# A change to a kernel

A Trainium2 kernel in raw Bass. Each change is traced through the code before it is run; then its result is given, and at the end why.

## The inputs

From the reference program:

~~~python
D_MODEL = 1024
BATCH = 1
SEQ = 512
DEPTH = 1
D_MIX = D_MODEL
ATTN_HEADS = 8
HEAD_DIM = 64
D_ATTN = ATTN_HEADS * HEAD_DIM
CONV_GROUPS = 8
D_CONV = D_MIX - D_ATTN
CONV_WIDTH = 3
IDX_HEADS = 8
IDX_DIM = 64
MAX_TOPK = 256
Q_BLOCK = 128
PEER_HEADS = 8
PEER_KEYS = 128
PEER_EXPERTS = PEER_KEYS * PEER_KEYS
PEER_HALF = 128
PEER_QDIM = 2 * PEER_HALF
PEER_TOPK = 16
EPS = 1e-6
SPLITS = [D_ATTN, D_ATTN, D_ATTN, D_CONV, D_CONV, D_CONV, IDX_HEADS * IDX_DIM, IDX_DIM, IDX_HEADS]
D_IN = sum(SPLITS)
CHUNK = 64
A_HEADS = 8
A_HEAD_DIM = 64
A_WIDTH = A_HEADS * A_HEAD_DIM
A_LEFT_CHUNKS = 8
A_BAND = (A_LEFT_CHUNKS + 1) * CHUNK
A_REL_CLIP = 256
A_N_REL = (CHUNK - 1) + A_REL_CLIP + 1
B_HEADS = 4
B_HEAD_DIM = 128
B_WIDTH = B_HEADS * B_HEAD_DIM
B_CONV = 4
C_WINDOWS = (2, 4, 8, 16)
C_GROUPS = 4
C_GROUP_DIM = 128
C_WIDTH = C_GROUPS * C_GROUP_DIM
N_BRANCH = 3
D_IN_2 = 3 * A_WIDTH + 4 * B_WIDTH + 2 * B_HEADS + C_WIDTH + N_BRANCH * D_MODEL
MOE_GROUPS = 4
def setup_inputs(seed=0):
    out = dict(first_inputs(seed))
    for name, value in second_inputs(seed + 1).items():
        if name != "x":
            out[name + "_2"] = value
    for name, value in third_inputs(seed + 2).items():
        if name != "x":
            out[name + "_3"] = value
    return out
def setup_inputs(seed=0):
    import zlib
    import numpy as np
    out = dict(_drawn_inputs(seed))
    spreads = {}
    factors = {'q_norm_w': 4.012,
     'k_norm_w': 4.426,
     'conv_b': 3.709,
     'gdn_dt_bias_2': 5.288,
     'norm_gain_3': 8.0,
     'w_in_3': 5.509,
     'b_forget_3': 8.0,
     'fox_qk_gain_3': 8.0,
     'moba_qk_gain_3': 8.0,
     'swa_qk_gain_3': 8.0,
     'sinks_3': 64.0,
     'w_out_3': 5.464,
     'rel_bias_3': 8.0}
    for name, (base, spread) in spreads.items():
        noise = np.random.default_rng([zlib.crc32(name.encode()), seed]).standard_normal(out[name].shape)
        drawn = base * np.exp(spread * noise) if base else spread * noise
        out[name] = __import__('jax').numpy.asarray(drawn.astype(out[name].dtype))
    for name, factor in factors.items():
        out[name] = (out[name] * factor).astype(out[name].dtype)
    return out
~~~

## The kernel

This version passes the check below. Parts that the changes do not touch are left out, as marked.

~~~python
import math
from contextlib import ExitStack
import numpy as np
import concourse.bass as bass
from concourse import mybir
ALU = mybir.AluOpType
ACT = mybir.ActivationFunctionType
AX = mybir.AxisListType.X
F32 = mybir.dt.float32
U32 = mybir.dt.uint32
I32 = mybir.dt.int32
F32R = mybir.dt.float32r
P = 128
L = 512
NT = L // P
D = 1024
KD = D // P
# ... lines 18 to 34 left out
    def sem(self, name):
        s = self.nc.alloc_semaphore(f"{self.tag}_{name}")
        self.sems.append(s)
        return s
# ... lines 39 to 45 left out
        self.eng, self.sem, self.n = eng, sem, 0
# ... lines 47 to 55 left out
def tile(t):
    return slice(t * P, (t + 1) * P)
# ... lines 58 to 79 left out
def two_parts(st, name, shape):
    return st.sb(name + "_high", shape, F32R), st.sb(name + "_low", shape, F32R)
HEADS, HD = 8, 64
DA = HEADS * HD
TOPK = 128
PH, PK, PT = 8, 128, 16
TAKEN = -3e38
# ... lines 87 to 99 stand in the diff
        v = st.sb("v", [P, 2, PT])
        ix = st.sb("ix", [P, 2, PT], U32)
        ixf = st.sb("ixf", [P, 2, PT])
        combo = st.sb("combo", [P, PT * PT])
        ts = st.sb("ts", [P, 2, PT])
        pos = st.sb("pos", [P, PT], U32)
        part = st.sb("part", [P, 2, PT], U32)
        partf = st.sb("partf", [P, 2, PT])
        pick = st.sb("pick", [P, 2, PT, PT])
        ef = st.sb("ef", [P, 2, PT])
        shift = st.sb("shift", [P, 2, PT])
        z = st.sb("z", [P, 1])
        uv = st.sb("uv", [P, R, 2, D])
        act_in = st.sb("act_in", [P, 2, PT])
# ... lines 114 to 120 stand in the diff
        uv_in = [st.sem(f"uv_in{i}") for i in range(R)]
        dotted, gelued, softened, weighed = st.sem("dotted"), st.sem("gelued"), st.sem("softened"), st.sem("weighed")
# ... lines 123 to 140 stand in the diff
            def _(pool):
                for g in range(G):
                    pool.wait_ge(chosen, g + 1)
                    for n in range(g * PT, (g + 1) * PT):
                        side, i = of_head(n)
                        if n >= R:
                            pool.wait_ge(added, n - R + 1)
                        pool.indirect_dma_start(uv[:, n % R, :, :].rearrange("p a d -> p (a d)"), None, A["peer_uv"],
                                                bass.IndirectOffsetOnAxis(ap=experts[:, side, i:i + 1], axis=0))\
# ... lines 150 to 168 stand in the diff
                        mm = nc.tensor.matmul(banks[h % 4][:, tile(j)], pqT[:, 2 * h + j, tile(0)], skT[:, 2 * h + j, :],
                                              start=True, stop=True)
                    mm.then_inc(scored, 1)
                def later_scores(t):
                    for b in range(4):
                        pe.wait_ge(moved, b + 5 if t == 1 else PH + 4 * (t - 2) + b + 1)
                        for j in range(4):
                            mm = nc.tensor.matmul(banks[b][:, tile(j)], pqT[:, 4 * b + j, tile(t)],
                                                  skT[:, 4 * b + j, :], start=True, stop=True)
                        mm.then_inc(scored, 1)
                def add_row(n):
                    t, m = place(n)
                    pe.wait_ge(diagonal, n + 1)
                    pe.wait_ge(uv_in[n % R], 16 * (n // R + 1))
                    for j in range(2):
# ... lines 184 to 202 stand in the diff
                        later_scores(1)
                for t in range(1, NT):
                    if t >= 2:
                        pe.wait_ge(stored, 2 * (t - 1))
# ... lines 207 to 211 left out
            def _(act):
                def scores(t):
                    if t >= 2:
                        act.wait_ge(used, PH * (t - 1))
                    for b in range(4):
                        act.wait_ge(scored, PH + 4 * (t - 1) + b + 1)
                        nc.scalar.activation(s[:, t % 2, 4 * b:4 * b + 4, :], banks[b][:, :]
                                             .rearrange("p (j k) -> p j k", j=4), ACT.Copy).then_inc(moved, 1)
                def exponentials(g):
# ... lines 221 to 264 stand in the diff
                    if h == 5 and 1 <= t < NT - 1:
                        scores(t + 1)
            @block.vector
            def _(dve):
# ... lines 269 to 284 left out
                def keys(g):
                    t, h = divmod(g, PH)
                    dve.wait_ge(moved, PH + 4 * (t - 1) + h // 2 + 1 if t else h + 1)
                    yield from top16([(s[:, t % 2, 2 * h + a, :], v[:, a, :], ix[:, a, :]) for a in range(2)])
                    chain.step(nc.vector.tensor_copy(ixf[:, :, :], ix[:, :, :]))
                    nc.vector.tensor_tensor(combo[:, :].rearrange("p (i j) -> p i j", i=PT),
                                            v[:, 0, :].unsqueeze(2).broadcast_to([P, PT, PT]),
                                            v[:, 1, :].unsqueeze(1).broadcast_to([P, PT, PT]),
# ... lines 293 to 301 left out
                    for a in range(2):
                        chain.step(nc.vector.tensor_tensor(
                            pick[:, a], partf[:, a, :].unsqueeze(2).broadcast_to([P, PT, PT]),
                            C["iota16"].unsqueeze(1).broadcast_to([P, PT, PT]), ALU.is_equal))
                        yield
                    chain.join()
                    for a in range(2):
                        chain.step(nc.vector.tensor_tensor(
                            pick[:, a], pick[:, a], ixf[:, a, :].unsqueeze(1).broadcast_to([P, PT, PT]), ALU.mult))
# ... lines 311 to 314 left out
                    chain(nc.vector.scalar_tensor_tensor(ef[:, 0], ef[:, 0], float(PK), ef[:, 1], ALU.mult, ALU.add))
# ... lines 316 to 323 left out
                def softmax(g):
                    dve.wait_ge(exped, g + 1)
                    chain(nc.vector.reduce_sum(z[:, 0:1], shift[:, g % 2, :], AX))
                    chain(nc.vector.reciprocal(z[:, :], z[:, :]))
                    nc.vector.tensor_scalar(weights[:, g % 2, :], shift[:, g % 2, :], z[:, 0:1], None, ALU.mult)\
# ... lines 329 to 336 stand in the diff
                def dot(n):
                    t, m = place(n)
                    side, i = of_head(n)
                    dve.wait_ge(uv_in[n % R], 16 * (n // R + 1))
                    nc.vector.tensor_tensor_reduce(uv[:, n % R, 0, :], uv[:, n % R, 0, :], h2[:, t, :], 1.0, 0.0,
                                                   ALU.mult, ALU.add, act_in[:, side, i:i + 1]).then_inc(dotted, 1)
                def collect(t):
                    dve.wait_ge(added, (t + 1) * E)
                    for j in range(2):
                        nc.vector.tensor_copy(out[:, t, j * BANK:(j + 1) * BANK], acc[t % 2][j][:, :])\
# ... lines 347 to 352 left out
                def finish(steps):
                    for _ in steps:
                        pass
                finish(keys(0))
                for g in range(G):
                    t, h = divmod(g, PH)
                    coming = keys(g + 1) if g + 1 < G else iter(())
                    for i in range(PT):
                        n = g * PT + i
# ... lines 362 to 369 stand in the diff
                    if h == 2 and t:
                        collect(t - 1)
                    if t == NT - 1 and 3 <= h < 3 + NT - 1:
                        if h == 3:
# ... lines 374 to 380 stand in the diff
                    chain.step(nc.vector.tensor_tensor(out[:, NT - 1, side], acc[(NT - 1) % 2][j][:, :], gate_row[:, side], ALU.mult))
                chain.join()
                chain(nc.vector.tensor_tensor(x[:, NT - 1, :], x[:, NT - 1, :], out[:, NT - 1, :], ALU.add))
def first_mixer(nc, A, C, x, gate2):
    W = A["w_in"]
    KB = 1024
    with Stage(nc, "firsts") as st:
        arena = Arena(nc, st, 175 * KB)
# ... lines 389 to 396 left out
        h2 = arena.at(0, "h2", [P, NT, D])
        mod = arena.at(16 * KB, "mod", [P, 4, D])
        RAW = 3
        raw = arena.at(32 * KB, "raw", [P, RAW, 1024])
# ... lines 401 to 405 left out
        h2T = arena.at(72 * KB, "h2T", [P, KD, L])
# ... lines 407 to 432 left out
        pieces, starts, ends, now = [], [], [], 0.0
        for part, period in plan:
            now += {"2": 18.0, "0": 26.0}.get(part_of(part), 0.0)
# ... lines 436 to 445 left out
        big, mid, spare, side = ([st.ps(f"{n}{i}") for i in range(2)] for n in ("acc", "mid", "spare", "side"))
        all_banks = (*big, *mid, *spare, *side)
        half0_banks, half1_banks = (*side, *big), (*mid, *spare)
        loaded = [st.sem(f"w_loaded{i}") for i in range(RAW)]
        high_done, low_done, bank_done = st.sem("w_high"), st.sem("w_low"), st.sem("bank_done")
        part_used, out_done = st.sem("part_used"), st.sem("out_done")
# ... lines 452 to 460 left out
        def wait_used(eng, p):
# ... lines 462 to 466 left out
            else:
                eng.wait_ge(out_done, 4)
# ... lines 469 to 489 left out
        def loads(sp_queue):
            yield -500.0
            sp_queue.dma_start(c_col[:, :], A["c_col"]).then_inc(c_in, 16)
            for n in range(8):
# ... lines 494 to 496 left out
                if n == 0:
                    sp_queue.dma_start(norm_row[:, :], A["norm1_w"].broadcast_to([P, D])).then_inc(rows_in, 16)
                    sp_queue.dma_start(mod1[:, :, :], A["b_ada"][:, 0:2 * D].rearrange("o (a n) -> o a n", a=2)
                                       .broadcast_to([P, 2, D])).then_inc(rows_in, 16)
                if 1 <= n <= 4:
                    sp_queue.dma_start(x[:, n - 1, :], A["x"][tile(n - 1), :]).then_inc(x_in[n - 1], 16)
            sp_queue.dma_start(C["all"], A["consts"]).then_inc(consts_in, 16)
            yield -60.0
            for dst, name in ((cw[:, :, :], "conv_w_col"), (cb[:, :], "conv_b_col"), (cgain[:, :], "conv_norm_col"),
                              (again[:, :], "attn_norm_col"), (qk_gain[:, :], "qk_norm_cols")):
                sp_queue.dma_start(dst, A[name]).then_inc(small_in, 16)
            for i, r in enumerate((2, 4, 3, 5)):
                sp_queue.dma_start(mod[:, i, :], A["b_ada"][:, r * D:(r + 1) * D].broadcast_to([P, D])).then_inc(mod_in, 16)
            yield 20.0
            sp_queue.wait_ge(rows_normed, NT)
            sp_queue.dma_start(norm_row[:, :], A["norm2_w"].broadcast_to([P, D])).then_inc(norm2_in, 16)
        def ada_in(sp_queue):
            for q in range(8 * (N_ADA - 4)):
                yield ada_key(q - 2) + 1.0
                if q >= 2:
                    sp_queue.wait_ge(ada_used, q - 1)
                j, k = 4 + q // 8, q % 8
                sp_queue.dma_start(ada_raw[:, q % 2, :], A["w_ada"][tile(k), column(j)]).then_inc(ada2_in[q % 2], 16)
            yield ada_key(8 * (N_ADA - 4)) + 8.0
            sp_queue.wait_ge(ada_out, N_ADA)
            sp_queue.dma_start(gate2, mod[0:1, 3, :]).then_inc(gate2_out, 16)
        def ada_tensor(pe):
# ... lines 524 to 534 left out
            for j in range(4, N_ADA):
# ... lines 536 to 542 left out
                nc.tensor.matmul(side[j % 2][:, :], C["ones"], ada_acc(j), start=True, stop=True).then_inc(ada_done, 1)
# ... lines 544 to 637 left out
        def weights_in(sp_queue):
            for p, piece in enumerate(pieces):
                yield -90.0 if p < RAW else starts[p - RAW] + 0.3 if p < HALF1 else split_key(p - RAW) + 2.0
                if p >= RAW:
                    sp_queue.wait_ge(low_done, p - RAW + 1)
                dst = raw[:, p % RAW, 0:piece["kb"] * piece["w"]].rearrange("p (k n) -> p k n", k=piece["kb"])
                sp_queue.dma_start(dst, piece["src"].rearrange("(k p) n -> p k n", p=P)).then_inc(loaded[p % RAW], 16)
# ... lines 645 to 653 left out
        def rounded(act):
            for p, piece in enumerate(pieces):
# ... lines 656 to 669 left out
                nc.scalar.activation(parts_of(p)[0], raw[:, p % RAW, 0:size], ACT.Copy).then_inc(high_done, 1)
        def rests(dve):
            for p, piece in enumerate(pieces):
# ... lines 673 to 676 left out
                nc.vector.tensor_tensor(wl, raw[:, p % RAW, 0:size], wh.bitcast(F32), ALU.subtract).then_inc(low_done, 1)
        def products(pe):
            for p, piece in enumerate(pieces[:HALF1]):
                name, m = piece["group"]
                yield starts[p]
                pe.wait_ge(low_done, p + 1)
# ... lines 683 to 686 left out
                if name == "out":
# ... lines 688 to 693 left out
                    for t in range(NT):
# ... lines 695 to 702 left out
                        if m == 3:
                            mm.then_inc(out_done, 1)
# ... lines 705 to 717 left out
            for t in range(NT):
                yield starts[HALF1] + 5.6 * t
                if t == 0:
                    pe.wait_ge(y_rooted, NT)
                    pe.wait_ge(scaled, n_works)
                    pe.wait_ge(low_done, len(pieces))
# ... lines 724 to 732 left out
                mm.then_inc(out_done, 1)
# ... lines 734 to 901 left out
        at = done_key("k", 3) + 19.0
# ... lines 903 to 1105 left out
        def spare_vector(dve):
# ... lines 1107 to 1113 left out
            for key, _, what, i in sorted(later):
# ... lines 1115 to 1141 left out
                else:
                    dve.wait_ge(y_normed, i + 1)
                    for b in range(4):
                        dve.wait_ge(y_high, 4 * i + b + 1)
                        nc.vector.scalar_tensor_tensor(yT[1][:, b, tile(i)], yr[:, b, tile(i)], again[:, b:b + 1],
                                                       yT[0][:, b, tile(i)].bitcast(F32), ALU.mult, ALU.subtract)\
# ... lines 1148 to 1153 stand in the diff
            return ends[HALF1 - 1] - 4.2 + 1.4 * t + 0.2
        def half1_key(t):
            return starts[HALF1] + 5.6 * (t + 1)
        def closed_vector(dve):
# ... lines 1158 to 1162 left out
            for key, what, t in sorted(later):
                yield key
                if what < 2:
                    n = NT * what + t
                    part = slice(BANK * what, BANK * what + BANK)
                    dve.wait_ge(out_done, n + 1)
# ... lines 1169 to 1178 left out
                elif what == 3:
# ... lines 1180 to 1182 left out
                    chain(nc.vector.scalar_tensor_tensor(h2[:, t, :], x[:, t, :], roots[:, t:t + 1], mod[:, 1, :], ALU.mult,
                                                         ALU.mult))
                    nc.vector.tensor_tensor(h2[:, t, :], h2[:, t, :], mod[:, 2, :], ALU.add).then_inc(h2_ready, 1)
                else:
                    dve.wait_ge(h2_turned, t + 1)
                    nc.vector.tensor_copy(h2T[turned_part(NT - 1, 1)], four(half0_banks[t % 4])).then_inc(h2_last, 1)
        def closed_scalar(act):
# ... lines 1190 to 1195 left out
            for key, what, t in sorted(later):
# ... lines 1197 to 1208 left out
                else:
# ... lines 1210 to 1212 left out
                    nc.scalar.activation(h2T[turned_part(t, half)], four(half0_banks[n % 4]), ACT.Copy).then_inc(h2_moved, 1)
        def closed_tensor(pe):
            for n in range(2 * NT):
# ... lines 1216 to 1220 left out
                for b in range(4):
                    tr = nc.tensor.transpose(half0_banks[n % 4][:, tile(b)], h2[:, t, tile(4 * half + b)], C["ident"])
                tr.then_inc(h2_turned, 1)
        with nc.Block(no_gpsimd_drain=True) as block:
            @block.sync
# ... lines 1226 to 1231 stand in the diff
                      closed_tensor(pe))
            @block.scalar
            def _(act):
                weave(rows_scalar(act), rounded(act), emptied_by_scalar(act), conv_scalar(act), spare_scalar(act),
                      rel_scalar(act), soft_scalar(act), closed_scalar(act))
            @block.vector
            def _(dve):
                weave(ada_vector(dve), rows_vector(dve), rests(dve), conv_vector(dve), spare_vector(dve), rel_vector(dve),
                      soft_vector(dve), closed_vector(dve))
                dve.wait_ge(h2_moved, 2 * NT - 1)
                dve.wait_ge(h2_last, 1)
        return arena.base, h2, h2T
def first_block(nc, A, C, x):
    KB = 1024
    with Stage(nc, "first") as blk:
        gate2 = nc.dram_tensor("gate2_row", (1, D), F32, kind="Internal").ap()
        base, h2, h2T = first_mixer(nc, A, C, x, gate2)
        clear_spent_semaphores(nc)
        with Stage(nc, "ffn") as ffn:
            arena = Arena(nc, ffn, 88 * KB)
            assert arena.base == base
            out = arena.at(72 * KB, "out", [P, NT, D])
            retrieval(nc, A, C, arena, h2, h2T, out, x, gate2)
CH = 64
A_CLIP = 256
BH, BD = 4, 128
BW = BH * BD
WINDOWS = (2, 4, 8, 16)
PADW = max(WINDOWS)
GROUPS, PER_GROUP = 4, 8
NE = GROUPS * PER_GROUP
FF = 512
# ... lines 1264 to 1290 left out
def more_layout(I, A):
    A["w_in_2"] = I["w_in_2"][0]
    at = np.clip(distances(), -(CH - 1), A_CLIP) + CH - 1
    A["bias_a"] = np.ascontiguousarray(I["attn_rel_bias_2"][0][:, at].transpose(1, 0, 2))
    A["gdn_conv_col"] = np.ascontiguousarray(columns(I["gdn_conv_w_2"][0]).transpose(0, 2, 1))
    A["a_log"], A["dt_bias"] = row(I["gdn_a_log_2"]), row(I["gdn_dt_bias_2"])
    A["pool_w"] = np.ascontiguousarray(I["pool_w_2"][0].transpose(1, 0, 2))
    A["pool_scale_col"] = columns(I["pool_scale_2"][0])
# ... lines 1299 to 1303 left out
    A["gate_bias_col"] = columns(np.asarray(I["gate_b_2"]).reshape(-1))
    A["gdn_norm_col"] = columns(np.asarray(I["gdn_norm_g_2"]).reshape(-1))
    A["w_out_2"] = I["w_out_2"][0]
    for n in ("ln1_g", "ln1_b", "ln2_g", "ln2_b"):
        A[n] = row(I[n + "_2"])
# ... lines 1309 to 1312 left out
class Arena:
    def __init__(self, nc, st, size):
        self.nc, self.tag, self.base = nc, st.tag, -(-nc.sbuf_base // 32) * 32
        st.sb("arena", [P, size // 4])
    def at(self, offset, name, shape, dt=F32):
        return self.nc.alloc_sbuf_tensor_at(f"{self.tag}_{name}", list(shape), dt, offset=self.base + offset)
# ... lines 1319 to 1334 left out
def mixers(nc, A, C, x):
    W = A["w_in_2"]
    KB = 1024
    with Stage(nc, "mixers") as st:
# ... lines 1339 to 1345 left out
        arena = Arena(nc, st, 175 * KB)
        xT = (arena.at(0, "xT_high", [P, KD, L], F32R), arena.at(16 * KB, "xT_low", [P, KD, L], F32R))
        yT_parts = (arena.at(0, "yT_high", [P, KD, L], F32R), arena.at(16 * KB, "yT_low", [P, KD, L], F32R))
        RAW = 3
        raw = arena.at(32 * KB, "raw", [P, RAW, 1024])
        high, low = (arena.at((44 + 8 * i) * KB, n, [P, 2, 1024], F32R) for i, n in enumerate(("high", "low")))
        at, qkv = 60 * KB, []
# ... lines 1353 to 1370 left out
        gate = {2: arena.at(late, "gate2", [P, KD, L]), 0: arena.at(late + 24 * KB, "gate0", [P, KD, L]),
# ... lines 1372 to 1386 left out
        pieces, starts, now = [], [], 0.0
# ... lines 1388 to 1429 left out
        high_done, low_done, bank_done = st.sem("w_high"), st.sem("w_low"), st.sem("bank_done")
# ... lines 1431 to 1433 left out
        gated = {n: st.sem(f"gate{n}_ready") for n in (0, 1, 2)}
# ... lines 1435 to 1443 left out
        part_used, out_done, closed = st.sem("part_used"), st.sem("out_done"), st.sem("closed")
# ... lines 1445 to 1463 left out
        def wait_used(eng, p):
# ... lines 1465 to 1469 left out
            else:
                eng.wait_ge(out_done, 4 * (i // 4) + 4)
        def wait_multiplied(eng, name, m):
            eng.wait_ge(bank_done, number[name, m] + 1)
        def weights_in(sp):
            for p, piece in enumerate(pieces):
                yield -100.0 if p < RAW else starts[max(0, p - RAW - 1)] + 0.3
                if p >= RAW:
                    sp.wait_ge(low_done, p - RAW + 1)
                dst = raw[:, p % RAW, 0:piece["kb"] * piece["w"]].rearrange("p (k n) -> p k n", k=piece["kb"])
                sp.dma_start(dst, piece["src"].rearrange("(k p) n -> p k n", p=P)).then_inc(loaded[p % RAW], 16)
        def products(pe):
            ready = {"o2": (pooled_low, 4), "o0": (band_low, 4), "o1": (delta_low, BH)}
            for p, piece in enumerate(pieces):
# ... lines 1484 to 1486 left out
                pe.wait_ge(low_done, p + 1)
# ... lines 1488 to 1490 left out
                for i, (name, m) in enumerate(piece["groups"]):
                    n = number[name, m]
                    if name == "out":
                        half, kp = divmod(m, 4)
                        pe.wait_ge(y_low, 2 * kp + 2)
                        for t in range(NT):
# ... lines 1497 to 1502 left out
                            if kp == 3:
                                mm.then_inc(out_done, 1)
# ... lines 1505 to 1537 left out
        def rounded(act):
            for p, piece in enumerate(pieces):
# ... lines 1540 to 1544 left out
                nc.scalar.activation(high[:, p % 2, 0:size], raw[:, p % RAW, 0:size], ACT.Copy).then_inc(high_done, 1)
        def rests(dve):
            for p, piece in enumerate(pieces):
# ... lines 1548 to 1550 left out
                nc.vector.tensor_tensor(low[:, p % 2, 0:size], raw[:, p % RAW, 0:size],
                                        high[:, p % 2, 0:size].bitcast(F32), ALU.subtract).then_inc(low_done, 1)
# ... lines 1553 to 1589 left out
        def gates_opened(act):
            for i in (2, 0, 1):
# ... lines 1592 to 1595 left out
                for part in range(2):
                    yield group_key[number[f"gate{i}", 4 * part + 3]] + 0.15
                    wait_emptied(act, f"gate{i}", 4 * part + 3)
# ... lines 1599 to 1636 left out
        def rows_closed(dve):
            for n in range(2 * NT):
                half, t = divmod(n, NT)
                yield group_key[number["out", 4 * half + 3]] - 4.0 + 1.5 * t
                dve.wait_ge(out_done, n + 1)
# ... lines 1642 to 1988 left out
        PE_STEPS, LV = 18, len(LEVELS) - 1
# ... lines 1990 to 2082 left out
        def delta_scalar(act, s):
            d, hs = stream_sems[s], slice(SH * s, SH * s + SH)
# ... lines 2085 to 2087 left out
            for t in range(NT):
                base = PE_STEPS * t
                yield hop(s, t, 1)
                act.wait_ge(d["pe"], base + 1)
# ... lines 2092 to 2094 left out
                act.wait_ge(d["pe"], base + 2)
# ... lines 2096 to 2100 left out
                act.wait_ge(d["pe"], base + 3)
                nc.scalar.activation(qkT[:, hs, :], half_bank(two), ACT.Copy).then_inc(d["qkT"], 1)
                for j in range(LV):
                    yield hop(s, t, 10 + 4 * j)
                    act.wait_ge(d["pe"], base + 4 + 2 * j)
                    nc.scalar.activation(X[:, hs, :], half_bank(two), ACT.Copy).then_inc(d["x"], 1)
                yield hop(s, t, 30)
                act.wait_ge(d["pe"], base + 14)
                nc.scalar.activation(wT[:, hs, :], half_bank(two), ACT.Copy).then_inc(d["wT"], 1)
                for c in range(2):
                    half = slice(CH * c, CH * c + CH)
                    yield hop(s, t, 34 + 4 * c)
                    act.wait_ge(d["pe"], base + 16 + 2 * c)
# ... lines 2114 to 2126 left out
        def delta_vector(dve, s):
            d, heads, hs = stream_sems[s], range(SH * s, SH * s + SH), slice(SH * s, SH * s + SH)
# ... lines 2129 to 2138 left out
            for t in range(NT):
                base = PE_STEPS * t
# ... lines 2141 to 2165 left out
                dve.wait_ge(d["pe"], base + 3)
# ... lines 2167 to 2181 left out
                for j in range(LV):
                    yield hop(s, t, 12 + 4 * j)
                    dve.wait_ge(d["pe"], base + 5 + 2 * j)
# ... lines 2185 to 2197 left out
                dve.wait_ge(d["pe"], base + 14)
                nc.vector.tensor_copy(uu[:, hs, :], half_bank(one)).then_inc(d["uu"], 1)
                dve.wait_ge(d["uu"], t + 1)
                for c in range(2):
                    half = slice(CH * c, CH * c + CH)
                    yield hop(s, t, 32 + 4 * c)
                    dve.wait_ge(d["pe"], base + 15 + 2 * c)
# ... lines 2205 to 2210 left out
                    dve.wait_ge(d["pe"], base + 16 + 2 * c)
# ... lines 2212 to 2267 left out
def routing(nc, A, C, x, st, f, rows):
    NL = GROUPS + NE
    raw, xg, ob, banks, wts, over, rows_in, rows_out, w_slot = (f[n] for n in ("raw", "xg", "ob", "banks", "wts", "over", "rows_in",
# ... lines 2271 to 2273 left out
    w_raw, w_high, w_low = st.sb("w_raw", [P, KD, NL]), st.sb("rw_high", [P, KD, NL], F32R), st.sb("rw_low", [P, KD, NL], F32R)
# ... lines 2275 to 2279 left out
    hits, before, pos, count = (st.sb(n, s) for n, s in (("hits", [P, NT, NE]), ("before", [P, NT, NE]), ("pos", [P, NT, NE]),
                                                         ("count", [P, NE])))
    at, most, facts = st.sb("at", [P, 2, NT]), st.sb("most", [P, 1]), st.sb("facts", [P, 2, NT, 4])
    filled, at_slot = (b.rearrange("p (c n) -> p c n", c=2 * NT) for b in (ob[:, 0, :], squares[:, :]))
    rows_loaded, router_loaded, last_loaded, x_stored, slots_made = (
        st.sem(n) for n in ("rows_loaded", "router_loaded", "last_loaded", "x_stored", "slots_made"))
    meaned, mean_ready, varied, rooted, x_ready, turned, x_high, x_low = (
        st.sem(n) for n in ("r_meaned", "r_mean_ready", "r_varied", "r_rooted", "r_x_ready", "r_turned", "r_x_high", "r_x_low"))
    eps_set, w_rounded, w_rest, routed, copied, lg_turned, cleared = (
        st.sem(n) for n in ("eps_set", "rw_rounded", "rw_rest", "routed", "routed_copied", "lg_turned", "xg_zeroed"))
# ... lines 2290 to 2356 left out
    def router_scalar(act):
        yield 9.5
        act.wait_ge(router_loaded, 32)
        nc.scalar.activation(w_high[:, :, :], w_raw[:, :, :], ACT.Copy).then_inc(w_rounded, 1)
# ... lines 2361 to 2390 left out
    def router_vector(dve):
# ... lines 2392 to 2399 left out
        nc.vector.tensor_tensor(w_low[:, :, :], w_raw[:, :, :], w_high[:, :, :].bitcast(F32), ALU.subtract).then_inc(w_rest, 1)
# ... lines 2401 to 2479 left out
    with nc.Block(no_gpsimd_drain=True) as block:
        @block.sync
        def _(sp):
            sp.dma_start(ob[:, 0, :], A["ln1_g"].broadcast_to([P, D])).then_inc(rows_loaded, 16)
            sp.dma_start(ob[:, 1, :], A["ln1_b"].broadcast_to([P, D])).then_inc(rows_loaded, 16)
            sp.dma_start(w_raw[:, :, :], A["router_w"].rearrange("(k p) n -> p k n", p=P)).then_inc(router_loaded, 16)
# ... lines 2486 to 2513 left out
def slotted_experts(nc, A, C, x, wts, over, rows):
    FB, HP, RAW, RING, XG = FF // P, KD // 2, 6, 3, 4
# ... lines 2516 to 2518 left out
    pieces = []
# ... lines 2520 to 2530 left out
    with Stage(nc, "slotted") as st:
        rows_in, rows_out, w_slot = st.sb("rows_in", [P, NE], U32), st.sb("rows_out", [P, NE], U32), st.sb("w_slot", [P, NE])
        raw = st.sb("raw", [P, RAW, HP * FF])
# ... lines 2534 to 2544 left out
        high_done, low_done, used = st.sem("w_high"), st.sem("w_low"), st.sem("w_used")
# ... lines 2546 to 2555 left out
        routing(nc, A, C, x, st, dict(raw=raw, xg=xg, ob=ob, high=high, low=low, wts=wts, over=over, rows_in=rows_in,
                                      rows_out=rows_out, w_slot=w_slot, x_rows=x_rows, results=results, scattered=scattered,
                                      weights_in=weights_in, RAW=RAW, act_h=act_h, banks=(*ps_x, *ps_h, ps_t, *ps_o, spare_bank)), rows)
        with nc.Block(no_gpsimd_drain=True) as block:
            @block.sync
            def _(sp):
                for p in range(RAW, len(pieces)):
                    sp.wait_ge(low_done, p - RAW + 1)
# ... lines 2564 to 2589 left out
            def _(pe):
# ... lines 2591 to 2604 left out
                def up(e, i):
                    p = place["up", e, i]
                    wh, wl = (b[:, p % RING, :].rearrange("p (k n) -> p k n", k=HP) for b in (high, low))
                    pe.wait_ge(low_done, p + 1)
# ... lines 2609 to 2619 left out
                def down(e, i):
                    p = place["down", e, i]
                    wh, wl = (b[:, p % RING, :].rearrange("p (k n) -> p k n", k=2) for b in (high, low))
                    pe.wait_ge(low_done, p + 1)
# ... lines 2624 to 2651 left out
            def _(act):
                def split(p):
# ... lines 2654 to 2656 left out
                    nc.scalar.activation(high[:, p % RING, :], raw[:, p % RAW, :], ACT.Copy).then_inc(high_done, 1)
# ... lines 2658 to 2699 left out
            def _(dve):
                def split(p):
                    dve.wait_ge(high_done, p + 1)
                    nc.vector.tensor_tensor(low[:, p % RING, :], raw[:, p % RAW, :], high[:, p % RING, :].bitcast(F32),
                                            ALU.subtract).then_inc(low_done, 1)
# ... lines 2705 to 2857 left out
GH = GW // HD
# ... lines 2859 to 2880 left out
WIN_AT = [P * t * (t + 1) // 2 for t in range(NT)]
ROWS_AT = 163 * 1024
def last_rows(nc):
    base = -(-nc.sbuf_base // 32) * 32
    return nc.alloc_sbuf_tensor_at("last_rows", [P, 3, D], F32, offset=base + ROWS_AT)
def third_block(nc, A, C, x, out, results, rows):
    W = A["w_in_3"]
    KB = 1024
    with Stage(nc, "third") as st:
        arena = Arena(nc, st, 175 * KB)
# ... lines 2891 to 2898 left out
        RAW = 3
        raw = arena.at(32 * KB, "raw", [P, RAW, 1024])
# ... lines 2901 to 2906 left out
        bias, gate = arena.at(132 * KB, "bias", [P, GH, WIN_AT[-1] + L]), arena.at(132 * KB, "gate", [P, KD, L])
        probs = arena.at(152 * KB, "probs", [P, 2, L])
        squares = arena.at(152 * KB, "squares", [P, D])
        lg, sp = arena.at(156 * KB, "lg", [P, 2, L]), arena.at(160 * KB, "sp", [P, 2, L])
# ... lines 2911 to 2930 left out
        pieces, starts, ends, now = [], [], [], 0.0
# ... lines 2932 to 2943 left out
        big, mid, spare, sb_bank = ([st.ps(f"{n}{i}") for i in range(2)] for n in ("acc", "mid", "spare", "stick"))
        out_banks = (*sb_bank, *mid, *spare, *big)
        loaded = [st.sem(f"w_loaded{i}") for i in range(RAW)]
        high_done, low_done, bank_done = st.sem("w_high"), st.sem("w_low"), st.sem("bank_done")
        part_used, out_done, closed, stored = st.sem("part_used"), st.sem("out_done"), st.sem("closed"), st.sem("stored")
        emptied = st.sem("emptied")
        small_in, rel_in, rel_masked = st.sem("small_in"), st.sem("rel_in"), st.sem("rel_masked")
        def wait_used(eng, p):
# ... lines 2952 to 2956 left out
            else:
                eng.wait_ge(out_done, 4 * (i // 4) + 4)
# ... lines 2959 to 3050 left out
        def weights_in(sp_queue):
            for p, piece in enumerate(pieces):
                yield -90.0 if p < RAW else starts[p - RAW] + 0.3
                if p >= RAW:
                    sp_queue.wait_ge(low_done, p - RAW + 1)
                dst = raw[:, p % RAW, 0:piece["kb"] * piece["w"]].rearrange("p (k n) -> p k n", k=piece["kb"])
                sp_queue.dma_start(dst, piece["src"].rearrange("(k p) n -> p k n", p=P)).then_inc(loaded[p % RAW], 16)
        def loads(sp_queue):
            yield -300.0
            for t in range(NT):
                sp_queue.dma_start(ya[:, t, :], results[tile(t), :]).then_inc(y_in[t], 16)
                sp_queue.dma_start(yb[:, t, :], results[L + P * t:L + P * t + P, :]).then_inc(y_in[t], 16)
            yield -80.0
            for dst, name, n in ((b4, "b_forget", GH), (sinks, "sinks", GH)):
                sp_queue.dma_start(dst[:, :], A[name].broadcast_to([P, n])).then_inc(small_in, 16)
            sp_queue.dma_start(gains[:, :], A["qk_gain_cols"]).then_inc(small_in, 16)
            sp_queue.dma_start(rel[:, :, :], A["bias_3"][:, 0:GH, :]).then_inc(rel_in, 16)
            sp_queue.dma_start(near[:, :, :], A["bias_3"][:, GH:, L - 2 * P:]).then_inc(rel_in, 16)
        def split_key(p):
            return starts[p - 1] + 0.1 if p else -5.0
        def rounded(act):
            for p, piece in enumerate(pieces):
# ... lines 3073 to 3077 left out
                nc.scalar.activation(high[:, p % 2, 0:size], raw[:, p % RAW, 0:size], ACT.Copy).then_inc(high_done, 1)
        def rests(dve):
            for p, piece in enumerate(pieces):
# ... lines 3081 to 3083 left out
                nc.vector.tensor_tensor(low[:, p % 2, 0:size], raw[:, p % RAW, 0:size],
                                        high[:, p % 2, 0:size].bitcast(F32), ALU.subtract).then_inc(low_done, 1)
        def products(pe):
            for p, piece in enumerate(pieces):
                name, m = piece["group"]
                yield starts[p]
                pe.wait_ge(low_done, p + 1)
# ... lines 3091 to 3094 left out
                if name == "out":
# ... lines 3096 to 3103 left out
                    for t in range(NT):
# ... lines 3105 to 3110 left out
                        if kp == 3:
                            mm.then_inc(out_done, 1)
# ... lines 3113 to 3150 left out
        def emptied_by_scalar(act):
            for p, piece in enumerate(pieces[:IN]):
# ... lines 3153 to 3171 left out
                elif name == "gate":
                    if m == 0:
                        act.wait_ge(biased, GH * NT)
                    nc.scalar.activation(gate[:, m, :], bank[:, :], ACT.Copy).then_inc(emptied, 1)
# ... lines 3176 to 3178 left out
        def gates_opened(act):
            for part in range(2):
                yield done_key("gate", 4 * part + 3) + 0.2
                act.wait_ge(emptied, number["gate", 4 * part + 3] + 1)
# ... lines 3183 to 3215 left out
        at = done_key("ff", 0) + 23.0
# ... lines 3217 to 3326 left out
        def spare_scalar(act):
# ... lines 3328 to 3331 left out
            for key, _, what, i in sorted(later):
# ... lines 3333 to 3347 left out
                else:
# ... lines 3349 to 3351 left out
                    nc.scalar.activation(yT[0][:, i, :], gate[:, i, :], ACT.Copy).then_inc(y_high, 1)
# ... lines 3353 to 3355 left out
        def spare_vector(dve):
# ... lines 3357 to 3365 left out
            for key, _, what, i in sorted(later):
# ... lines 3367 to 3404 left out
                elif what == "y":
# ... lines 3406 to 3410 left out
                    nc.vector.tensor_tensor(gate[:, i, :], gate[:, i, :], yr[:, i, :], ALU.mult).then_inc(y_gated, 1)
# ... lines 3412 to 3650 left out
    A = {"consts": np.concatenate(list(CONSTS.values()), axis=1)}
# ... lines 3652 to 3671 left out
def program(nc, A, out, blocks=(1, 2, 3)):
# ... lines 3673 to 3676 left out
        C = {name: consts[:, a:a + w] for name, (a, w) in CONST_AT.items()}
# ... lines 3678 to 3686 left out
def columns(v):
# ... lines 3688 to 3696 left out
    A = {n: nc.dram_tensor("in_" + n, a.shape, mybir.dt.from_np(a.dtype), kind="ExternalInput").ap()
         for n, a in arrays.items()}
# ... lines 3699 to 3702 left out
~~~

## The check

Each version is built for the chip and then run in the instruction-level simulator with its race detector on. The run must end, and the outputs must be finite and agree with the reference within bounds. A version can fail by a data race, a semaphore race, a deadlock, NaN or inf, wrong values, a read of memory that it has not written, or a refusal by the build. The simulator fills memory that was never written with NaN and refuses most reads of bytes that still belong to an earlier tile.

## Change 1, to the kernel above

~~~diff
--- before.py
+++ after.py
@@ -87,13 +87,17 @@
 def retrieval(nc, A, C, arena, h2, h2T, out, x, gate):
     E, R, G, FEW = PH * PT, 10, NT * PH, 4
     N = G * PT
-    KB, NQ, AHEAD = 1024, 2 * PH, 10
+    KB, NQ, AHEAD = 1024, 2 * PH, 6
     pqT, skT = arena.at(16 * KB, "pqT", [P, NQ, L]), arena.at(48 * KB, "skT", [P, NQ, PK])
     s = arena.at(56 * KB, "s", [P, 2, NQ, PK])
     gate_row = arena.at(16 * KB, "gate_row", [P, D])
     w_raw = arena.at(64 * KB, "w_raw", [P, 2, KD, P])
-    woven = {0: (10,), 1: (11,), 2: (12,), 3: (13,), 4: (14, 15)}
-    scores_after = {1: 5, 3: 6, 4: 7}
+    w_first = arena.at(32 * KB, "w_first", [P, 2, KD, P])
+    woven = {h: (AHEAD + 2 * h, AHEAD + 2 * h + 1) for h in range((NQ - AHEAD) // 2)}
+    scores_after = {h: AHEAD // 2 + h for h in woven}
+    firsts = [q * FEW for q in range(N // FEW - 1)] + [N - 4, N - 2, N - 1]
+    group_of = {n: q for q, n in enumerate(firsts)}
+    counts = [b - a for a, b in zip(firsts, firsts[1:] + [N])]
     with Stage(nc, "peer") as st:
         experts = st.sb("experts", [P, 2, PT], U32)
         weights = st.sb("weights", [P, 2, PT])
@@ -114,7 +118,8 @@
         diag = st.sb("diag", [P, 4, P])
         banks = [st.ps(f"s{i}") for i in range(4)]
         acc = [[st.ps(f"acc{i}{j}") for j in range(2)] for i in range(2)]
-        w_in, sk_in, multiplied, q_moved = [st.sem(f"wq_in{i}") for i in range(2)], st.sem("sk_in"), st.sem("multiplied"), st.sem("q_moved")
+        w_in, multiplied, q_moved = [st.sem(f"wq_in{i}") for i in range(4)], st.sem("multiplied"), st.sem("q_moved")
+        near_done, near_moved = st.sem("near_done"), st.sem("near_moved")
         scored, moved = st.sem("scored"), st.sem("scores_moved")
         shifted, exped, used, done = st.sem("shifted"), st.sem("exponentials"), st.sem("scores_used"), st.sem("chain")
         chosen = st.sem("experts_chosen")
@@ -123,18 +128,22 @@
         diagonal, added, stored, gate_in = st.sem("diagonal"), st.sem("added"), st.sem("stored"), st.sem("gate_in")
         def place(n):
             return n // E, n % E
+        def place_of(m):
+            return m % 4 if m < 12 else 2 + m % 2
+        def query_weights(m):
+            return (w_first, w_raw)[place_of(m) // 2][:, m % 2]
         def of_head(n):
             return n // PT % 2, n % PT
         with nc.Block(no_gpsimd_drain=True) as block:
             @block.sync
             def _(sp):
-                for m in range(NQ):
-                    if m >= 2:
+                for m in range(2, NQ):
+                    if m >= 12:
                         sp.wait_ge(multiplied, m - 1)
-                    sp.dma_start(w_raw[:, m % 2], A["peer_wq"][:, tile(m)].rearrange("(k p) n -> p k n", p=P))\
-                        .then_inc(w_in[m % 2], 16)
-                    if m == 1:
-                        sp.dma_start(skT[:, :, :], A["subkeys_T"]).then_inc(sk_in, 16)
+                    elif m >= 4:
+                        sp.wait_ge(multiplied, m - 3)
+                    sp.dma_start(query_weights(m), A["peer_wq"][:, tile(m)].rearrange("(k p) n -> p k n", p=P))\
+                        .then_inc(w_in[place_of(m)], 16)
                 sp.wait_ge(scored, PH + 4 * (NT - 1))
                 sp.dma_start(gate_row[:, :], gate.broadcast_to([P, D])).then_inc(gate_in, 16)
             @block.gpsimd
@@ -150,19 +159,26 @@
                             .then_inc(uv_in[n % R], 16)
             @block.tensor
             def _(pe):
+                def near_product(m):
+                    for k in range(KD):
+                        mm = nc.tensor.matmul(acc[1][m][:, 0:P], w_first[:, m, k, :], h2T[:, k, 0:P], start=(k == 0),
+                                              stop=(k == KD - 1))
+                    mm.then_inc(near_done, 1)
                 def product(m, k):
-                    if k == 0:
-                        pe.wait_ge(w_in[m % 2], 16 * (m // 2 + 1))
-                        if m >= 2:
-                            pe.wait_ge(q_moved, m - 1)
-                    mm = nc.tensor.matmul(acc[1][m % 2][:, :], w_raw[:, m % 2, k, :], h2T[:, k, :], start=(k == 0),
-                                          stop=(k == KD - 1))
+                    columns = slice(P, L) if m < 2 else slice(0, L)
+                    if k == 0 and m >= 2:
+                        rounds = sum(place_of(i) == place_of(m) for i in range(2, m + 1))
+                        pe.wait_ge(w_in[place_of(m)], 16 * rounds)
+                        pe.wait_ge(q_moved, m - 1)
+                    mm = nc.tensor.matmul(acc[1][m % 2][:, columns], query_weights(m)[:, k, :], h2T[:, k, columns],
+                                          start=(k == 0), stop=(k == KD - 1))
                     if k == KD - 1:
                         mm.then_inc(multiplied, 1)
                 def first_scores(h):
-                    pe.wait_ge(q_moved, 2 * h + 2)
                     if h == 0:
-                        pe.wait_ge(sk_in, 16)
+                        pe.wait_ge(near_moved, 2)
+                    else:
+                        pe.wait_ge(q_moved, 2 * h + 2)
                     if h >= 4:
                         pe.wait_ge(moved, h - 3)
                     for j in range(2):
@@ -184,19 +200,20 @@
                         mm = nc.tensor.matmul(acc[t % 2][j][:, :], diag[:, n % 4, :], uv[:, n % R, 1, j * BANK:(j + 1) * BANK],
                                               start=(m == 0), stop=(m == E - 1))
                     mm.then_inc(added, 1)
+                near_product(0)
+                near_product(1)
                 for m in range(AHEAD):
                     for k in range(KD):
                         product(m, k)
-                    if m >= 2 and m % 2 == 0:
-                        first_scores(m // 2 - 1)
-                first_scores(AHEAD // 2 - 1)
+                    if m == 0:
+                        first_scores(0)
+                    if m >= 3 and m % 2 == 1:
+                        first_scores(m // 2)
                 for h in range(PH):
-                    steps = [(m, k) for m in woven.get(h, ()) for k in range(KD)]
-                    per = len(steps) // KD
                     for i in range(PT):
                         add_row(h * PT + i)
-                        for step in steps[i * per:(i + 1) * per]:
-                            product(*step)
+                        if h in woven:
+                            product(woven[h][i // KD], i % KD)
                     if h in scores_after:
                         first_scores(scores_after[h])
                     if h == 5:
@@ -221,44 +238,50 @@
                     act.wait_ge(shifted, g + 1)
                     nc.scalar.activation(shift[:, g % 2, :], shift[:, g % 2, :], ACT.Exp).then_inc(exped, 1)
                 def gelu(q):
-                    side, i = of_head(q * FEW)
-                    act.wait_ge(dotted, (q + 1) * FEW)
-                    nc.scalar.activation(act_in[:, side, i:i + FEW], act_in[:, side, i:i + FEW], ACT.Gelu_apprx_tanh)\
+                    side, i = of_head(firsts[q])
+                    few = slice(i, i + counts[q])
+                    act.wait_ge(dotted, firsts[q] + counts[q])
+                    nc.scalar.activation(act_in[:, side, few], act_in[:, side, few], ACT.Gelu_apprx_tanh)\
                       .then_inc(gelued, 1)
                 def diagonals(q):
                     act.wait_ge(weighed, q + 1)
-                    for n in range(q * FEW, (q + 1) * FEW):
+                    for n in range(firsts[q], firsts[q] + counts[q]):
                         side, i = of_head(n)
                         if n >= 4:
                             act.wait_ge(added, n - 3)
                         nc.scalar.activation(diag[:, n % 4, :], C["ident"], ACT.Copy, scale=weights[:, side, i:i + 1])\
                           .then_inc(diagonal, 1)
+                def near_copied(m):
+                    act.wait_ge(near_done, m + 1)
+                    nc.scalar.activation(pqT[:, m, 0:P], acc[1][m][:, 0:P], ACT.Copy).then_inc(near_moved, 1)
                 def query_moved(m):
+                    columns = slice(P, L) if m < 2 else slice(0, L)
                     act.wait_ge(multiplied, m + 1)
-                    nc.scalar.activation(pqT[:, m, :], acc[1][m % 2][:, :], ACT.Copy).then_inc(q_moved, 1)
+                    nc.scalar.activation(pqT[:, m, columns], acc[1][m % 2][:, columns], ACT.Copy).then_inc(q_moved, 1)
                 def first_scores(h):
                     act.wait_ge(scored, h + 1)
                     nc.scalar.activation(s[:, 0, 2 * h:2 * h + 2, :], banks[h % 4][:, 0:2 * PK].rearrange("p (j k) -> p j k", j=2),
                                          ACT.Copy).then_inc(moved, 1)
+                near_copied(0)
+                near_copied(1)
+                first_scores(0)
                 for m in range(AHEAD):
                     query_moved(m)
                     if m >= 3 and m % 2 == 1:
-                        first_scores(m // 2 - 1)
-                    if m == 4:
+                        first_scores(m // 2)
+                    if m == 3:
                         exponentials(0)
-                first_scores(AHEAD // 2 - 1)
                 for g in range(G):
                     t, h = divmod(g, PH)
-                    for i in range(PT // FEW):
-                        q = g * (PT // FEW) + i
+                    mine = [q for q, n in enumerate(firsts) if n // PT == g]
+                    for i, q in enumerate(mine):
                         gelu(q)
                         diagonals(q)
                         if i == 2 and g + 1 < G:
                             exponentials(g + 1)
-                        if i == 2 and g < PH:
-                            for m in woven.get(g, ()):
-                                query_moved(m)
-                    if g < PH and g in scores_after:
+                        if i >= 2 and g in woven:
+                            query_moved(woven[g][i - 2])
+                    if g in scores_after:
                         first_scores(scores_after[g])
                     if g == 5:
                         scores(1)
@@ -329,8 +352,8 @@
                       .then_inc(softened, 1)
                     dve.wait_ge(softened, g + 1)
                 def weigh(q):
-                    side, i = of_head(q * FEW)
-                    few = slice(i, i + FEW)
+                    side, i = of_head(firsts[q])
+                    few = slice(i, i + counts[q])
                     dve.wait_ge(gelued, q + 1)
                     nc.vector.tensor_tensor(weights[:, side, few], weights[:, side, few], act_in[:, side, few],
                                             ALU.mult).then_inc(weighed, 1)
@@ -362,8 +385,8 @@
                         dot(n)
                         if i == 1:
                             softmax(g)
-                        if n >= FEW and i % FEW == 0:
-                            weigh(n // FEW - 1)
+                        if n and n in group_of:
+                            weigh(group_of[n] - 1)
                         for _ in range(3):
                             next(coming, None)
                     finish(coming)
@@ -374,7 +397,7 @@
                             dve.wait_ge(gate_in, 16)
                             dve.wait_ge(stored, 2 * (NT - 1))
                         finish(opened(h - 3))
-                weigh(N // FEW - 1)
+                weigh(len(firsts) - 1)
                 dve.wait_ge(added, N)
                 for j in range(2):
                     side = slice(j * BANK, (j + 1) * BANK)
@@ -1148,6 +1171,7 @@
                           .then_inc(y_low, 1)
         gated, closed, half_squared, whole, rooted2, h2_ready = (st.sem(n) for n in ("gated", "closed", "half_squared", "whole",
                                                                                      "rooted2", "h2_ready"))
+        query_in, subkeys = st.sem("query_in"), arena.at(48 * KB, "subkeys", [P, 2 * PH, PK])
         h2_chain, h2_turned, h2_moved, h2_last = (st.sem(n) for n in ("h2_chain", "h2_turned", "h2_moved", "h2_last"))
         og = temp
         def half0_key(t):
@@ -1226,6 +1250,13 @@
             def _(sp_queue):
                 weave(loads(sp_queue), weights_in(sp_queue), ada_in(sp_queue))
                 sp_queue.wait_ge(gate2_out, 16)
+                sp_queue.wait_ge(low_done, len(pieces))
+                for m in range(2):
+                    sp_queue.dma_start(raw[:, m, :].rearrange("p (k n) -> p k n", k=KD),
+                                       A["peer_wq"][:, tile(m)].rearrange("(k p) n -> p k n", p=P)).then_inc(query_in, 16)
+                sp_queue.wait_ge(out_done, 4)
+                sp_queue.dma_start(subkeys[:, :, :], A["subkeys_T"]).then_inc(query_in, 16)
+                sp_queue.wait_ge(query_in, 48)
             @block.tensor
             def _(pe):
                 weave(ada_tensor(pe), rows_tensor(pe), products(pe), spare_tensor(pe), rel_tensor(pe), soft_tensor(pe),
~~~

### Trace

1. Hunks in order.
- Constants: AHEAD 10→6, new `w_first` at 32 KB, `woven`, `scores_after`, and group tables `firsts`, `group_of`, `counts`.
- Semaphores: `w_in` becomes four, `sk_in` goes, `near_done` and `near_moved` come.
- sync: loads start at m=2 and rotate over four places.
- tensor: `near_product` into `acc[1][m][:, 0:P]`, `product` split by columns, `first_scores(0)` on `near_moved`, new weaving.
- scalar: `near_copied`, column-limited `query_moved`, uneven gelu groups.
- vector: `weigh` over the uneven groups.
- `first_mixer`: `query_in`, `subkeys` at 48 KB, and sync DMAs into `raw` and `subkeys`.

2. Bytes. `pqT` is 16×2 KB at 16..48 KB. `w_first` is 8 KB at 32..40 KB, so slot 0 lies on `pqT` rows 8 and 9, and slot 1 on rows 10 and 11. Does a copy into `pqT` hit weights still needed? Slot 0 holds m=0,4,8 and slot 1 holds 1,5,9. Row 8 is written by `query_moved(8)` after `act.wait_ge(multiplied, m + 1)` = 9, when product 8 has read slot 0 for the last time. Row 10 waits for 11, after product 9. That wait closes it.

3. `w_raw` at 64..72 KB lies on `s[:, 1]`, which `scores(1)` writes at g=5. Its `scored` wait is fed by `later_scores(1)` at h=5, after product 15 at h=4. Ordered by the PE's order and that semaphore.

4. Load ring. m=2,3 go to `w_raw` unguarded in a fresh block. m=4 waits multiplied ≥ 1 (product 0 freed slot 0); m=11 waits ≥ 8 (product 7). m=12 has place 2, last held by 10, and waits ≥ 11. m=15 waits ≥ 14, for product 13. Rounds: place 2 sees 2,6,10,12,14, so m=12 waits 64. Place 0 counts 4 and 8, so m=8 waits 32. Each later load on a place is issued only after the PE consumed the earlier one, so no two loads on one semaphore are in flight together.

5. Groups. `firsts` is 0,4,...,504,508,510,511, 130 entries, with counts ending 4,2,1,1. First trip: dot(4), then weigh(0). A middle trip: n=256 gives weigh(63). Last: n=508 gives weigh(126), n=510 weigh(127), n=511 weigh(128), then weigh(129). `gelu(127)` needs dotted 510, which dot(509) meets before weigh(127). `gelu(128)` needs 511, met by dot(510). No cycle, and the column slices 12:14, 14:15, 15:16 stay within 16.

6. Is there a deadlock at the start? ACT: `near_copied(0)`, `near_copied(1)`, then `first_scores(0)` waits scored 1. PE: both near products, product 0, then `first_scores(0)` on near_moved 2. That is met. Product 2 waits q_moved 1, given after the scores copy. At m=3 the PE runs `first_scores(1)` on q_moved 4; ACT does `query_moved(3)` before its copy. `exponentials(0)` waits shifted 1, and `keys(0)` needs only moved 1. It runs.

7. Woven part. h=0: product 6 after rows 0..7, product 7 after rows 8..15. ACT does `query_moved(6)` after `diagonals(2)`, which needs added 8; row 7 precedes. `query_moved(7)` follows `diagonals(3)`, needing added 12. `first_scores(3)` waits q_moved 8. Last, h=4: products 14 and 15, then `first_scores(7)` on q_moved 16, which also drains `acc[1]` before rows of t=1. `keys(g+1)` finds its moved count each time, for example moved 4 for `keys(3)`, supplied at the end of g=0.

8. PSUM at the start. PE order is `near_product(0)` into `acc[1][0][:, 0:P]`, `near_product(1)` into `acc[1][1][:, 0:P]`, then `product(0, k)` into `acc[1][0][:, P:L]`. ACT's `near_copied(0)` reads `acc[1][0][:, 0:P]` after near_done 1. Does anything hold product 0 until that read ends? The wait block in `product` is `if k == 0 and m >= 2`, so m=0 waits for nothing. `pe.wait_ge(near_moved, 2)` stands in `first_scores(0)`, called only after all eight steps of product 0. The columns are disjoint, yet both lie in one 2 KB bank on all four quadrants.

9. The Trainium skill's PSUM page says two engines in one bank and quadrant at once collide, even at disjoint columns, and asks for semaphores by bank. Here the PE write and the ACT read of bank `acc[1][0]` have no ordering. The only separation is that eight matmuls of `near_product(1)` lie between, which is time and not order. For m=1 the wait in `first_scores(0)` precedes product 1, so `acc[1][1]` is covered. The product's `start=True` clears only bits, so values in 0:P would survive.

10. Handover. Raw slots 0 and 1 are 32..40 KB, the same bytes as `w_first`. `low_done` at len(pieces) shows that the subtraction, the last reader, is done. `query_in` 48 covers all three loads, and the base assertion ties `subkeys` to `skT` at 48..56 KB, written before the block ends. Does `out_done` 4 free 48..56 KB? It covers the first half's four row tiles. The second half's products reach 8. Where the second half's split weights lie is left out (lines 407 to 432 and `parts_of`), as is the rest of `wait_used`, so this stays unproved; a half-1 part placed there would be a second race.

11. Weighing. Ring, counts, groups and overlays close. The open place is product 0 writing the bank from which `near_copied(0)` reads, with no semaphore between; a check by order and bank reports it on every schedule, while one by bytes or by simulated time would let it through. The subkeys load is a weaker second suspicion of the same kind. The forecast is a data race on the PSUM bank.

Verdict before the run: it fails with a data race (chance of passing: 40 in 100).

### Result

The version read memory that it had not written, or went out of bounds.

~~~text
RuntimeError: Attempt to read data for sbuf tensor ffn_w_first_3672 (id: 73) accessed memory that's potentially conflicting with
  - firsts_raw_57 (line 1349, 
~~~

## Trying a fix

The message, cut after `line 1349`, says that a read through `ffn_w_first_3672` (id 73) met bytes that still belong to `firsts_raw_57`. `first_mixer` loads query weights 0 and 1 through `raw[:, m, :]`, at 32 to 40 KB. `retrieval` then allocates a new tensor `w_first` at 32 KB, and `near_product(0)` reads it before any write through that tensor. Equal addresses do not pass ownership on; the change's line `w_first = arena.at(...)` set this off. `subkeys` and `skT` at 48 KB have the same slip, one read later. The read must use the tensor that was written, as `h2` and `h2T` already do. Returning `raw` and `subkeys` keeps the early loads, whereas a fresh load in `retrieval` would undo the change's aim.

~~~diff
--- before.py
+++ after.py
@@ -85,13 +85,12 @@
 PH, PK, PT = 8, 128, 16
 TAKEN = -3e38
-def retrieval(nc, A, C, arena, h2, h2T, out, x, gate):
+def retrieval(nc, A, C, arena, h2, h2T, out, x, gate, raw, skT):
     E, R, G, FEW = PH * PT, 10, NT * PH, 4
     N = G * PT
     KB, NQ, AHEAD = 1024, 2 * PH, 6
-    pqT, skT = arena.at(16 * KB, "pqT", [P, NQ, L]), arena.at(48 * KB, "skT", [P, NQ, PK])
+    pqT = arena.at(16 * KB, "pqT", [P, NQ, L])
     s = arena.at(56 * KB, "s", [P, 2, NQ, PK])
     gate_row = arena.at(16 * KB, "gate_row", [P, D])
     w_raw = arena.at(64 * KB, "w_raw", [P, 2, KD, P])
-    w_first = arena.at(32 * KB, "w_first", [P, 2, KD, P])
     woven = {h: (AHEAD + 2 * h, AHEAD + 2 * h + 1) for h in range((NQ - AHEAD) // 2)}
     scores_after = {h: AHEAD // 2 + h for h in woven}
@@ -132,5 +131,7 @@
             return m % 4 if m < 12 else 2 + m % 2
         def query_weights(m):
-            return (w_first, w_raw)[place_of(m) // 2][:, m % 2]
+            if place_of(m) < 2:
+                return raw[:, m % 2, :].rearrange("p (k n) -> p k n", k=KD)
+            return w_raw[:, m % 2]
         def of_head(n):
             return n // PT % 2, n % PT
@@ -162,5 +163,5 @@
                 def near_product(m):
                     for k in range(KD):
-                        mm = nc.tensor.matmul(acc[1][m][:, 0:P], w_first[:, m, k, :], h2T[:, k, 0:P], start=(k == 0),
+                        mm = nc.tensor.matmul(acc[1][m][:, 0:P], raw[:, m, tile(k)], h2T[:, k, 0:P], start=(k == 0),
                                               stop=(k == KD - 1))
                     mm.then_inc(near_done, 1)
@@ -1272,10 +1273,10 @@
                 dve.wait_ge(h2_moved, 2 * NT - 1)
                 dve.wait_ge(h2_last, 1)
-        return arena.base, h2, h2T
+        return arena.base, h2, h2T, raw, subkeys
 def first_block(nc, A, C, x):
     KB = 1024
     with Stage(nc, "first") as blk:
         gate2 = nc.dram_tensor("gate2_row", (1, D), F32, kind="Internal").ap()
-        base, h2, h2T = first_mixer(nc, A, C, x, gate2)
+        base, h2, h2T, raw, subkeys = first_mixer(nc, A, C, x, gate2)
         clear_spent_semaphores(nc)
         with Stage(nc, "ffn") as ffn:
@@ -1283,5 +1284,5 @@
             assert arena.base == base
             out = arena.at(72 * KB, "out", [P, NT, D])
-            retrieval(nc, A, C, arena, h2, h2T, out, x, gate2)
+            retrieval(nc, A, C, arena, h2, h2T, out, x, gate2, raw, subkeys)
 CH = 64
 A_CLIP = 256
~~~

Writer and reader now share one tensor for both handovers. Each 1024-element row of `raw` splits into the same eight blocks of 128, and `subkeys` has the shape of `skT`, so no address or space total changes. The stopped run may have hidden the missing order between product 0 and `near_copied(0)` on bank `acc[1][0]`, steps 8 and 9 of the trace. A check by bank would report that next, and it is the main risk. Chance of passing: 66 in 100.

The patched version failed with a data race.

~~~text
PsumBankConflict: PSUM bank conflict (core 0): Activation READ(peer_acc10) and the earlier PE WRITE(peer_acc10) both use PSUM bank 6, partitions 0-31, and nothing orders them: the earlier instruction is PE instruction #1337 and engine Activation is only synchronized with PE instructions through #1328. Two engines may not access one 2048-byte PSUM bank within the same 32-partition quadrant at the same time, reads included and whether or not their bytes overlap (here partitions 0-127 on PE and 0-127 on Activation): the bank is one single-ported RAM per partition and the hardware does not arbitrate. On trn2 the NEFF runs to completion and NRT reports TRAINIUM_NC_ERROR_TYPE_PSUM_COLLISION (NRT_EXEC_COMPLETED_WITH_ERR, code 1004), a colliding read can return corrupted data and a colliding Activation or DVE write is mostly dropped; measured for every pairing of a PE write, an Activation read or write and a DVE read or write in one block, clean across quadrants and across banks. Order the two with a semaphore wait, or put them on different banks. (neuron-cc's scheduler fences such pairs, in
~~~

### A second try, on top of the first

The first try cured its fault: the ownership refusal is gone and the collision that it hid shows. The message, cut after "in", pairs ACT's read of `peer_acc10`, bank 6, with PE instruction 1337; ACT is synchronized only through 1328. Counting back, 1337 is the first matmul of `product(0, 0)`, 1329 to 1336 are `near_product(1)`, and 1328 ends `near_product(0)`, which gives `near_done` 1. That is the gap of steps 8 and 9. The change's `if k == 0 and m >= 2` gives product 0 no wait, though `near_copied(0)` reads its bank. PE has to wait for that copy's `near_moved`, at `k == 0`. Product 1 is already behind `near_moved` 2 in `first_scores(0)`; the same line states both waits.

~~~diff
--- before.py
+++ after.py
@@ -168,4 +168,6 @@
                 def product(m, k):
                     columns = slice(P, L) if m < 2 else slice(0, L)
+                    if k == 0 and m < 2:
+                        pe.wait_ge(near_moved, m + 1)
                     if k == 0 and m >= 2:
                         rounds = sum(place_of(i) == place_of(m) for i in range(2, m + 1))
~~~

ACT's copies need only `near_done`, which the PE gives before either new wait, so no cycle arises. Product 0 then writes its bank after the read has ended. From product 2 on, `q_moved` m - 1 covers each bank, and `first_scores(7)` waits for 16 before rows of t=1 use `acc[1]`. A later fault, unseen because the run stopped here, is the remaining risk; the rings and uneven groups recount cleanly. Chance of passing: 86 in 100.

The patched version passed the check.

The run confirms that ACT's read of `acc[1][0]` and product 0's writes to that bank are now ordered, and that both handovers pass (not run on a chip). The wait cures the collision; it gives up overlap between product 0 and `near_copied(0)`. For m=1 it repeats existing order. "has to wait" is too strong: a bank that product 0 does not write would also do. "one read later" is wrong: both near products and product 0 precede the `skT` read.

## Why change 1 failed

Ownership, from the check as described: most reads are refused while their bytes still belong to an earlier tensor, and a write through the new tensor would have passed them on. Before the change `retrieval` loaded and read under one name. The first try changes no address and no wait, only the tensor names by which the check judges ownership. A chip addresses bytes, so that repair only quiets the check.

Banks, from the PSUM page: order by bank and quadrant, even for disjoint columns. Before, products 0 and 1 had separate banks, and `q_moved` guarded each reuse.

The trace in hindsight. Step 10 stopped short. It noted rightly that raw slots are "the same bytes as `w_first`" and that "`query_in` 48 covers all three loads", but closed the handover on address and order alone. It never asked under which name the bytes were written; `w_first = arena.at(32 * KB` beside `raw[:, m, :].rearrange` showed it, and so did `skT` beside `subkeys`. Step 11 repeated the error with "overlays close".

Steps 8 and 9 were right: the second run reported the bank collision that they describe. The forecast named a real fault, but the ownership read stopped the first run before it. The `subkeys` load that step 10 also doubts, behind `out_done` 4, stands unchanged in the patched version. The race detector did not complain of it in the run that passed, but the lines that would show why it is ordered are left out.

To carry over. When a change reads bytes through another tensor at the same address than the one that wrote them, as in a preload for the next stage, check that each read goes through the tensor that last wrote its bytes: equal offsets and a completed wait do not satisfy this simulator's ownership check. A fault that the trace has found may still stand behind the first one reported.
